# A change to a kernel

A Trainium2 kernel in Tile. Each change is traced through the code before it is run; then its result is given, and at the end why.

## The inputs

From the reference program:

~~~python
D_MODEL = 1024
BATCH = 1
SEQ = 256
DEPTH = 2
N_HEADS_A = 8
HEAD_DIM_A = 64
KV_LATENT = 256
IDX_HEADS = 8
IDX_DIM = 64
TOPK_MAX = 256
Q_BLOCK = 128
SSM_D_INNER = 1024
SSM_HEADS = 16
SSM_HEAD_DIM = SSM_D_INNER // SSM_HEADS
SSM_GROUPS = 2
SSM_STATE = 128
SSM_CONV = 4
SSM_CHUNK = 128
SC_WIDTH = D_MODEL
SC_CONV = 3
D_FF = -(-8 * D_MODEL // (3 * 256)) * 256
EPS = 1e-6
A_SIZES = (N_HEADS_A * HEAD_DIM_A, KV_LATENT, IDX_HEADS * IDX_DIM, IDX_DIM, IDX_HEADS)
B_SIZES = (SSM_D_INNER, SSM_D_INNER + 2 * SSM_GROUPS * SSM_STATE, SSM_HEADS)
D_IN_EVEN = sum(A_SIZES) + sum(B_SIZES)
D_OUT_EVEN = N_HEADS_A * HEAD_DIM_A + SSM_D_INNER
DEPTH_2 = 1
HEAD_DIM = 64
FOX_HEADS = 8
SWA_HEADS = 8
SWA_KV_HEADS = 2
SWA_GROUP = SWA_HEADS // SWA_KV_HEADS
WINDOW = 128
ROPE_THETA = 10000.0
N_GROUPS = 8
EXPERTS_PER_GROUP = 8
N_EXPERTS = N_GROUPS * EXPERTS_PER_GROUP
TOP_K = 2
D_EXPERT = D_MODEL // 2
MOE_BLOCK = 128
FOX_W = FOX_HEADS * HEAD_DIM
N_IN = sum(IN_SPLITS)
def setup_inputs(seed=0):
    out = dict(first_inputs(seed))
    for name, value in second_inputs(seed + 1).items():
        if name != "x":
            out[name + "_2"] = value
    return out
def setup_inputs(seed=0):
    import zlib
    import numpy as np
    out = dict(_drawn_inputs(seed))
    spreads = {}
    factors = {'l0_kv_norm': 5.283,
     'l1_ffn_norm': 3.944,
     'b_gate_2': 8.0,
     'attn_sinks_2': 5.156,
     'b_group_2': 8.0,
     'b_expert_2': 7.894,
     'l0_conv_b': 2.671,
     'l0_ssm_norm': 3.369}
    for name, (base, spread) in spreads.items():
        noise = np.random.default_rng([zlib.crc32(name.encode()), seed]).standard_normal(out[name].shape)
        drawn = base * np.exp(spread * noise) if base else spread * noise
        out[name] = __import__('jax').numpy.asarray(drawn.astype(out[name].dtype))
    for name, factor in factors.items():
        out[name] = (out[name] * factor).astype(out[name].dtype)
    return out
~~~

## The kernel

This version passes the check below. Parts that the changes do not touch are left out, as marked.

~~~python
from contextlib import ExitStack
import itertools
import numpy as np
import concourse.bass as bass
import concourse.tile as tile
from concourse import mybir
F32 = mybir.dt.float32
F32R = mybir.dt.float32r
BF16 = mybir.dt.bfloat16
I32 = mybir.dt.int32
AF = mybir.ActivationFunctionType
ALU = mybir.AluOpType
AX = mybir.AxisListType
PSUM = bass.MemoryType.PSUM
P = 128
T = 256
D = 1024
KT = D // P
DFF = 2816
NSTEP = DFF // 256
EPS = 1e-6
BIG = 2.0 ** 100
TAKEN = -3.0e38
# ... lines 24 to 35 stand in the diff
DBANK = "wk"
NLAST = 3
WIDE = range(4, NE - 2)
MAGIC = 1.5 * 2.0 ** 23
TWO_PI = (6.28125, 0.0019350051879882812, 2 * np.pi - 6.28125 - 0.0019350051879882812)
KEPT_COLS = [
    ("ident", 128), ("iota4", 128), ("rev", 8), ("g_ffn2", 8), ("g_fin2", 8), ("brout", 72),
# ... lines 43 to 67 left out
class Turn:
    units = HALVES
    def __init__(self, net, gain, head=None):
        self.net, self.gain = net, gain
# ... lines 72 to 74 left out
        self.ss = net.sm.tile([P, 2], F32, tag="ss", name="ss")
    def part(self, b, cols):
        net, nc = self.net, self.net.nc
        k0, k1 = (c // P for c in cols)
        ps = net.flip(b, range(k0, k1))
# ... lines 80 to 82 left out
        nc.scalar.activation(self.xh[:, ks, dst], xg, AF.Copy)
# ... lines 84 to 86 left out
    def done(self, b):
        self.net.square(self.ss, b)
    def rstd(self):
        return self.net.rstd_of(self.net.sm, self.ss, 2, D, "rstd")
class FinalTurn(Turn):
    def __init__(self, net):
        super().__init__(net, net.gain2)
        self.ss2 = net.sm.tile([P, 2], F32, tag="ss", name="ss2")
    def done(self, b):
        super().done(b)
        x = self.net.x[:, b]
        self.net.nc.vector.tensor_tensor(x, x, self.net.fn, op=ALU.mult)
        self.net.square(self.ss2, b)
class Routing:
# ... lines 101 to 103 left out
    def __init__(self, net):
        self.net, mp = net, net.moe
# ... lines 106 to 108 left out
        net.keys = mp.tile([P, 2, 2], F32, name="keys")
        net.rstd3 = mp.tile([P, 2], F32, name="rstd3")
        self.ss = mp.tile([P, 2], F32, name="ss3")
        self.lg = mp.tile([P, 2, 72], F32, name="lg")
        self.xT = [mp.tile([P, KT, P], F32, tag="xe", name="xT3", bufs=2) for _ in range(2)]
        self.ps = {}
    def part(self, b, cols):
        net, nc = self.net, self.net.nc
        k0, k1 = (c // P for c in cols)
        ps = net.flip(b, range(k0, k1))
        if b:
            nc.vector.tensor_copy(self.xT[b][:, k0:k1], ps)
        else:
            nc.scalar.copy(self.xT[b][:, k0:k1], ps)
    def use(self, b, cols):
        net, nc = self.net, self.net.nc
        if not cols[0]:
            self.ps[b] = net.wk()
        for k in range(cols[0] // P, cols[1] // P):
            self.last = nc.tensor.matmul(self.ps[b][:, :72], self.xT[b][:, k], self.wr[:, k],
                                         start=k == 0, stop=k == KT - 1)
    def done(self, b):
        net, nc = self.net, self.net.nc
        net.square(self.ss, b)
        rstd = net.rstd_of(net.moe, self.ss[:, b:b + 1], 1, D, net.rstd3[:, b:b + 1])
        nc.vector.scalar_tensor_tensor(self.lg[:, b], self.ps[b][:, :72], rstd, net.c("brout"),
                                       op0=ALU.mult, op1=ALU.add)
class Net:
# ... lines 137 to 139 left out
        self.ringslot = None
# ... lines 141 to 143 left out
    def c(self, name, a=0, b=None):
        cst, (o, w) = next((t, at[name]) for t, at in ((self.kept, KO), (self.cst, DO), (self.cst0, LO)) if name in at)
        return cst[:, o + a:o + (w if b is None else b)]
# ... lines 147 to 149 left out
    def chunk(self, src, n=1024):
# ... lines 151 to 164 left out
        mm(ps, sh, mh, start=start, stop=False, **kw)
        mm(ps, sh, ml, start=False, stop=False, **kw)
        mm(ps, sl, mh, start=False, stop=stop, **kw)
    def acc(self):
        return self.psA.tile([P, 512], F32, tag="acc", name="acc")
    def wk(self):
        return self.psB.tile([P, 512], F32, tag="wk", name="wk")
    def btype(self, srcs, xh, xl, first=None, ps=None):
        ps = self.acc() if ps is None else ps
# ... lines 174 to 179 left out
    def wide(self, ps, h3, l3, xx):
# ... lines 181 to 201 left out
        ps = self.wk()
        for i, col in enumerate(cols):
            self.nc.tensor.matmul(ps[:, i * P:(i + 1) * P], col.to_broadcast([P, P]), self.c("ident"),
                                  start=True, stop=True)
        self.nc.scalar.copy(dst, ps[:, :n * P])
    def out_chunk(self, src, accs, yh, yl, kt, first):
        hi, lo = self.chunk(src)
        for b in range(2):
            for half in range(2):
                sl = slice(half * 512, half * 512 + 512)
                self.mm3(accs[b][half], yh[:, kt, b * P:b * P + P], yl[:, kt, b * P:b * P + P],
                         hi[:, sl], lo[:, sl], first, False)
    def residual(self, accs, b, cols, scale=None):
        nc, (c0, c1) = self.nc, cols
# ... lines 216 to 220 left out
    def out_last(self, srcs, ys, accs, first, turn, scale=None, loaded=None):
        parts = [self.chunk(src) for src in srcs]
# ... lines 223 to 225 left out
        for b in range(2):
            for cols in units[b]:
                half, n, sl = cols[0] // 512, 0, slice(*cols)
# ... lines 229 to 252 left out
    def square(self, ss, b):
        junk = self.xt.tile([P, D], BF16, tag="xg", name="junk", bufs=2)
        self.nc.scalar.activation(junk, self.x[:, b], AF.Square, accum_out=ss[:, b:b + 1])
    def flip(self, b, ks):
        ps = self.wk()
        for i, k in enumerate(ks):
            self.nc.tensor.transpose(ps[:, i * P:i * P + P], self.x[:, b, k * P:k * P + P], self.c("ident"))
# ... lines 260 to 266 left out
        nc.vector.tensor_tensor(rest, ps, b[0], op=ALU.subtract)
# ... lines 268 to 273 left out
    def rows(self, rstd):
        rb = self.sm.tile([P, T], F32, tag="rb", name="rb")
        self.row_of([rstd[:, 0:1], rstd[:, 1:2]], rb)
        return rb
# ... lines 278 to 280 left out
    def attend(self, pool, b, qT, kT, v, vcol, mask, oh, ol, bias=None, sinks=None):
# ... lines 282 to 298 left out
        def softmax(hs, rows, ps):
# ... lines 300 to 305 left out
            pt = pool.tile([P, 2, T], F32, tag="at_p", name="at_p", bufs=4)
            for j in range(2):
                nc.scalar.activation(pt[:, j, :ns], ps[:, j, :ns], AF.Exp, bias=mx[:, 1, j:j + 1], scale=0.125,
                                     accum_out=mx[:, 2, j:j + 1])
# ... lines 310 to 324 left out
                        nc.tensor.transpose(tp[:, i * P:i * P + P], pt[:, j, s * P:s * P + P], self.c("ident"))
# ... lines 326 to 342 left out
    def begin(self, ctx, dense):
# ... lines 344 to 351 left out
        self.sm = dense.enter_context(tc.tile_pool(name="small", bufs=2))
# ... lines 353 to 363 left out
        nc.vector.tensor_scalar(self.negI, self.c("ident"), -BIG, None, op0=ALU.mult)
# ... lines 365 to 371 left out
    def layer0(self, turn):
        tc, nc, d = self.tc, self.nc, self.d
        with ExitStack() as ctx:
# ... lines 375 to 387 left out
            for q in range(4):
                if q % 2 == 0:
                    xr = self.ring.tile([P, 1024], F32, tag="raw", name="xr")
                sl = slice(q % 2 * 512, q % 2 * 512 + 512)
                nc.sync.dma_start(xr[:, sl], d["xT"][:, q * 512:q * 512 + 512])
                g0.append(self.chunk(d["l0_g0"][q], 2 * NG0))
                for k in range(2 * q, 2 * q + 2):
                    g, src = ga[:, k:k + 1], xr[:, (k % 4) * T:(k % 4) * T + T]
# ... lines 396 to 403 left out
            ss = self.sm.tile([P, 2], F32, tag="ss", name="ss")
            self.square(ss, 0)
            junk = self.xt.tile([P, D], BF16, tag="xg", name="junk", bufs=2)
            nc.vector.scalar_tensor_tensor(junk, self.x[:, 1], 1.0, self.x[:, 1], op0=ALU.mult, op1=ALU.mult,
                                           accum_out=ss[:, 1:2])
# ... lines 409 to 423 left out
            with tc.tile_pool(name="dsa", bufs=1) as dp:
# ... lines 425 to 440 left out
                for b in range(2):
# ... lines 442 to 447 left out
                    junk = self.xt.tile([P, D], BF16, tag="xg", name="junk", bufs=2)
# ... lines 449 to 494 left out
                for b in range(2):
# ... lines 496 to 498 left out
                    first = True
                    for q4 in range(2):
# ... lines 501 to 505 left out
                        for hs, _, ps in pairs:
                            rl = dp.tile([P, 2, T], F32, tag="rl", name="rl", bufs=2)
                            nc.scalar.activation(rl[:, :, :ns], ps[:, :, :ns], AF.Relu)
                            for j, h in enumerate(hs):
                                if first:
                                    nc.vector.tensor_scalar(sc, prev, -BIG, None, op0=ALU.mult)
                                    first = False
# ... lines 513 to 526 left out
                conv, cbt, decays, gate = self.mamba_in(xh, xl, rb2, xs, zs, bc, cb, eb)
# ... lines 528 to 542 left out
        ps = self.wk()
# ... lines 544 to 550 left out
        ps = self.wk()
# ... lines 552 to 557 left out
    def mamba_in(self, xh, xl, rb2, xs, zs, bc, cb, eb):
# ... lines 559 to 581 left out
        def gate(q):
# ... lines 583 to 602 left out
    def mamba(self, ctx, xs, zs, cb, dt, decays, yah, yal, turn):
        tc, nc, d, cv = self.tc, self.nc, self.d, self.cv
        mp = ctx.enter_context(tc.tile_pool(name="mam", bufs=1))
# ... lines 606 to 612 left out
                    nc.tensor.transpose(ps[:, i * P:i * P + P], xs[:, g * 4 + i, b * P:b * P + P], self.c("ident"))
# ... lines 614 to 619 left out
        ss = mp.tile([P, 4], F32, name="ssg")
# ... lines 621 to 652 left out
        def project(c0, uh, ul, k0, scale, turn=None):
# ... lines 654 to 669 left out
        nc.scalar.activation(e, t, AF.Exp, scale=-1.0)
# ... lines 671 to 692 left out
    def ffn(self, turn, w, nxt):
        tc, nc, d = self.tc, self.nc, self.d
        with tc.tile_pool(name="ffn", bufs=2) as fp:
# ... lines 696 to 719 left out
            def up(i):
                src = d[w + "_gu_b"]
                s = fp.tile([P, 2, T], F32, tag="s", name="s")
                h = fp.tile([P, 2, T], F32, tag="h", name="h")
                self.btype2(s, src[4 * i:4 * i + 2], turn.xx, self.wk)
                nc.vector.tensor_tensor(s, s, rb2, op=ALU.mult)
                nc.scalar.activation(s, s, AF.Silu)
                self.btype2(h, src[4 * i + 2:4 * i + 4], turn.xx, self.wk)
                nc.vector.tensor_tensor(h, h, s, op=ALU.mult)
                return h
            if w == "l0":
                self.angles(fp)
            else:
                self.fn = fp.tile([P, D], F32, name="fn", bufs=1)
# ... lines 734 to 742 left out
            last = step(new)
# ... lines 744 to 747 left out
    def layer1(self, turn, nxt):
        tc, nc, d = self.tc, self.nc, self.d
        with tc.tile_pool(name="l1", bufs=2) as lp:
# ... lines 751 to 819 left out
    def mixer(self, turn):
        tc, nc, d = self.tc, self.nc, self.d
        gates_pool = tc.tile_pool(name="b2", bufs=1)
        with gates_pool as gp:
            oh = [gp.tile([P, 4, T], F32R, name=f"oh{i}") for i in range(2)]
            ol = [gp.tile([P, 4, T], F32R, name=f"ol{i}") for i in range(2)]
            gates = [gp.tile([P, KT, T], F32, name=f"gate{i}") for i in range(2)]
            with tc.tile_pool(name="att2", bufs=1) as ap:
                xh, xl = turn.xh, turn.xl
                r1, ss = turn.rstd(), turn.ss2
                rr = self.sm.tile([P, 2], F32, tag="rr", name="rr")
                nc.vector.tensor_tensor(rr, r1, r1, op=ALU.mult)
                nc.vector.tensor_tensor(ss, ss, rr, op=ALU.mult)
                r2 = self.rstd_of(self.sm, ss, 2, D, "r2")
                nc.vector.tensor_tensor(rr, r1, r2, op=ALU.mult)
                rb = self.rows(rr)
# ... lines 836 to 840 left out
                for b in range(2):
# ... lines 842 to 844 left out
                    nc.scalar.activation(qk[:, b, 512:], ps[b][:, 8:136], AF.Copy, scale=r)
                    nc.scalar.activation(vs[:, b], ps[b][:, 136:264], AF.Copy, scale=r)
# ... lines 847 to 864 left out
                for b in range(2):
                    nc.scalar.activation(qk[:, b, :512], ps[b], AF.Copy, scale=rr[:, b:b + 1])
# ... lines 867 to 878 left out
                    for i in range(4):
                        nc.tensor.transpose(tp[:, i * P:i * P + P], ro[:, i * P:i * P + P], self.c("ident"))
                    nc.scalar.copy(qsT[:, :, b * P:b * P + P], tp.rearrange("p (a t) -> p a t", a=4))
                    tp = self.wk()
                    for i in range(2):
                        for par in range(2):
                            nc.tensor.matmul(tp[par * 64:par * 64 + 64, i * P:i * P + P],
                                             ro[:, 512 + i * 64:576 + i * 64], self.c("ident"), start=True, stop=True)
                    nc.scalar.copy(ksT[:, :, b * P:b * P + P], tp[:, :256].rearrange("p (a t) -> p a t", a=2))
                for b in range(2):
                    self.attend(ap, b, qsT, lambda h, rows: ksT[rows, h // 4], vs, lambda h: (h // 4) * 64,
# ... lines 890 to 898 left out
                for b in range(2):
                    nc.scalar.activation(vf[:, b], ps[b], AF.Copy, scale=rr[:, b:b + 1])
# ... lines 901 to 903 left out
                for b in range(2):
                    self.attend(ap, b, qT, lambda h, rows: kT[rows, h // 2], vf, lambda h: h * 64,
                                self.m_causal if b else self.m_causal[:, P:], oh[0], ol[0], bias=bias)
            for b in range(2):
                nc.scalar.activation(self.x[:, b], self.x[:, b], AF.Copy, scale=r1[:, b:b + 1])
# ... lines 909 to 918 stand in the diff
                for m in range(2):
                    nc.scalar.activation(g[:, m], g[:, m], AF.Sigmoid,
                                         bias=self.c("bgate", 2 * i + m, 2 * i + m + 1))
            mm = self.xt.tile([P, KT, 2, T], F32R, tag="xx", name="mm")
            mh, ml = (mm[:, :, i] for i in range(2))
# ... lines 924 to 930 stand in the diff
                        ps = self.wk()
                        for m in range(2):
                            c0 = m * P
                            for k in range(4):
                                self.mm3(ps[:, m * T:m * T + T], h3[:, k, c0:c0 + P], l3[:, k, c0:c0 + P],
                                         oh[s][:, k], ol[s][:, k], k == 0, k == 3)
                        g = gates[s][:, 4 * i + 2 * j:4 * i + 2 * j + 2]
                        nc.vector.tensor_tensor(g, ps.rearrange("p (m t) -> p m t", m=2), g, op=ALU.mult)
                for j in range(2):
                    sl = slice(4 * i + 2 * j, 4 * i + 2 * j + 2)
                    g = gates[0][:, sl]
                    nc.vector.tensor_tensor(g, g, gates[1][:, sl], op=ALU.add)
                    nc.scalar.activation(mh[:, sl], g, AF.Copy)
                    nc.vector.tensor_tensor(ml[:, sl], g, mh[:, sl].bitcast(F32), op=ALU.subtract)
# ... lines 945 to 948 left out
        turn = Routing(self)
        last = range(8 - NLAST, 8)
        self.out_last([d["b2_out"][c] for c in last], [(mh, ml, c) for c in last], accs, False, turn,
# ... lines 952 to 982 stand in the diff
        for b in range(2):
            self.nc.vector.match_replace(out[:, b], top[:, b], v[:, b], TAKEN)
        return out
    def route(self, rp, lg):
# ... lines 987 to 992 left out
        sel = rp.tile([P, 2, 8], F32, name="rsel")
# ... lines 994 to 1002 left out
        self.busy(self.x[:, 0, :256], 2, top.rearrange("p b j -> p (b j)"))
# ... lines 1004 to 1015 left out
        ps = self.wk()
# ... lines 1017 to 1024 left out
    def gates(self, rp):
        nc = self.nc
        lg, gm, grp, sel, top, ex, og4, eb = self.chosen
# ... lines 1028 to 1031 left out
        for b in range(2):
            nc.scalar.activation(eg[:, b], lg[:, b, :8], AF.Exp, bias=ng[:, b:b + 1], accum_out=sg[:, b:b + 1])
# ... lines 1034 to 1065 left out
        ps = self.wk()
# ... lines 1067 to 1072 left out
        nc.vector.tensor_scalar(thr, thr, ps[:NE, 0:1], 0.0, op0=ALU.is_lt, op1=ALU.add, accum_out=more)
        nc.vector.tensor_copy(more16, more)
        ps = self.wk()
# ... lines 1076 to 1091 left out
    def gather(self, pool, dest, sel, n):
        nc = self.nc
        g = self.c("g_ffn2")
        rows = pool.tile([P, 512], F32, tag="rows", name="rows", bufs=1)
        if n == 32:
            ps = self.wk()
            for b in range(2):
                for c in range(4):
                    nc.tensor.matmul(ps[32 * c:32 * c + 32, :256], sel[:, b], self.x[:, b, 256 * c:256 * c + 256],
                                     start=b == 0, stop=b == 1, tile_position=(0, 32 * c))
            nc.scalar.copy(rows[:, :256], ps[:, :256])
            pt = self.wk()
            for h in range(2):
                nc.tensor.transpose(pt[:, h * P:h * P + P], rows[:, h * P:h * P + P], self.c("ident"))
            nc.vector.tensor_tensor(dest.rearrange("p (c h) n -> p h c n", h=2),
                                    pt[:, :256].rearrange("p (h c n) -> p h c n", h=2, c=4),
                                    g.rearrange("p (c h) -> p h c", h=2)[:, :, :, None].to_broadcast([P, 2, 4, n]),
                                    op=ALU.mult)
            return
        halves = []
        for i in range(2):
            ps = self.wk()
            for b in range(2):
                nc.tensor.matmul(ps[:n], sel[:, b], self.x[:, b, 512 * i:512 * i + 512], start=b == 0, stop=b == 1)
            halves.append(ps)
        for i in range(2):
            if i:
                rows = pool.tile([P, 512], F32, tag="rows", name="rows", bufs=1)
            nc.scalar.copy(rows[:n], halves[i][:n])
            pt = self.wk()
            for j in range(4):
# ... lines 1123 to 1154 stand in the diff
        ps = self.wk()
        for b in range(2):
            nc.tensor.transpose(ps[:, b * P:b * P + P], dg[:, b], self.c("ident"))
        dT = pool.tile([P, T], F32, tag="dT", name="dT", bufs=1)
        nc.scalar.copy(dT, ps[:, :T])
        return dT
    def combine(self, y, dT, cs=range(4), last=False):
        nc = self.nc
        for b in range(2):
            for c in cs:
                r = slice(32 * c, 32 * c + 32)
                nc.tensor.matmul(self.res[c][:, b * 256:b * 256 + 256], dT[r, b * P:b * P + P], y[r], start=False,
                                 stop=last and b == 1, tile_position=(32 * c, 0), skip_group_check=True)
    def combine4(self, y4, dT):
        for c in range(4):
            for b in range(2):
                self.nc.tensor.matmul(self.res[c][:, b * 256:b * 256 + 256], dT[:, b * P:b * P + P],
# ... lines 1172 to 1175 left out
                self.nc.vector.tensor_scalar(dest[:, b, 32 * i:32 * i + 32], self.c("iota4", 0, 32),
                                             self.rk[:, b, e + i:e + i + 1], factor(b, e + i),
                                             op0=ALU.is_equal, op1=ALU.mult)
# ... lines 1179 to 1220 stand in the diff
                if n < 4:
                    nc.vector.memset(dg, 0.0)
                self.picks(dg, e, n, lambda b, e: self.gt[:, b, e:e + 1])
                y4 = mp.tile([P, D], F32, tag="y4", name="y4", bufs=1)
                if n < 4:
                    nc.vector.memset(y4[32 * n:], 0.0)
            if last:
                dg = mp.tile([P, 2, P], F32, tag="dg", name="dg", bufs=1)
# ... lines 1229 to 1239 stand in the diff
            ps = self.wk()
            for k in range(4):
                for c in range(4):
                    self.down(ps, h, w2, k, c)
            for c in range(4):
                copy = nc.vector.tensor_copy if c % 2 else nc.scalar.copy
# ... lines 1246 to 1259 stand in the diff
    def busy(self, rhs, n, lhs=None):
        lhs = self.c("ident") if lhs is None else lhs
        ps = self.wk()[:lhs.shape[-1], :rhs.shape[-1]]
# ... lines 1263 to 1269 stand in the diff
        tc, nc, d = self.tc, self.nc, self.d
        ci = mp.tile([P, 1], F32, name="ci")
        nc.vector.memset(ci, 0.0)
        n = nc.values_load(self.nmore[0:1, 0:1], min_val=0, max_val=16,
                           skip_runtime_bounds_check_because="512 assignments hold at most 15 rounds past the first")
        with tc.If(n > 0), tc.For_i(0, n, 1):
# ... lines 1276 to 1278 left out
            nc.vector.tensor_scalar(ne, self.ends[0:1], ci[0:1], 0.0, op0=ALU.is_le, op1=ALU.add, accum_out=ef)
# ... lines 1280 to 1287 left out
            dg = mp.tile([P, 2, P], F32, name="mdg")
            tt = mp.tile([P, P], F32, name="mtt")
            for b in range(2):
# ... lines 1291 to 1294 left out
                nc.vector.tensor_scalar(dg[:, b], io, k1, self.pr[:, 0, b:b + 1], op0=ALU.is_equal, op1=ALU.mult)
                nc.vector.tensor_scalar(tt, io, k2, self.pr[:, 1, b:b + 1], op0=ALU.is_equal, op1=ALU.mult)
                nc.vector.tensor_tensor(dg[:, b], dg[:, b], tt, op=ALU.add)
            xe = mp.tile([P, 8, 32], F32, name="mxe")
            self.gather(mp, xe, sel, 32)
            ps = self.wk()
# ... lines 1301 to 1319 stand in the diff
                                         w[:, c % 2 * 256:c % 2 * 256 + 256], start=k == 0, stop=k == 3,
                                         tile_position=(0, 32 * c))
            y = mp.tile([P, D], F32, tag="y4", name="y", bufs=1)[:, :256]
            nc.vector.tensor_copy(y, ps[:, :256])
            self.combine(y, self.spread(mp, dg))
    def finish(self, mp, h, w2, dg, fn):
        nc = self.nc
        fn = fn.rearrange("p (c n) -> p c n", c=4)
# ... lines 1328 to 1372 stand in the diff
        net.outer = ctx
        with ExitStack() as dense:
            net.begin(ctx, dense)
            net.xt = dense.enter_context(tc.tile_pool(name="xt", bufs=1))
            with ExitStack() as bufs2:
                net.xt = bufs2.enter_context(tc.tile_pool(name="xt", bufs=1))
                with ExitStack() as accs:
                    net.psA = accs.enter_context(tc.tile_pool(name="psA", bufs=4, space=PSUM))
                    with ExitStack() as bufs:
                        net.ring = bufs.enter_context(tc.tile_pool(name="ring", bufs=6))
                        net.parts = bufs.enter_context(tc.tile_pool(name="parts", bufs=6))
# ... lines 1384 to 1386 left out
                        net.dump("x1f", net.x)
                        turn = net.layer1(turn, lambda: Turn(net, net.c("g_ffn1"), net.ffn_head("l1")))
                        net.dump("x1c", net.x)
# ... lines 1390 to 1402 stand in the diff
                with tc.issue_after(net.ranked.ins if c == 3 else rt.last.ins):
# ... lines 1404 to 1410 stand in the diff
    n = w.shape[1] // P
    return np.ascontiguousarray(w.reshape(KT, P, n, P).transpose(2, 1, 0, 3).reshape(n, P, 1024))
def a_tiles(w, m=512):
    n = w.shape[1] // m
    return np.ascontiguousarray(w.reshape(4, 2, P, n, m).transpose(3, 0, 2, 1, 4).reshape(4 * n, P, 2 * m))
def o_tiles(w):
    return np.ascontiguousarray(w.reshape(-1, P, 1024))
def kcols(g):
    return g.reshape(-1, P).T
def rep(v):
    return np.broadcast_to(v.reshape(1, -1), (P, v.size))
def layouts(i):
    f = np.float32
    d = {}
    d["x"] = np.ascontiguousarray(i["x"].reshape(2, P, D).transpose(1, 0, 2))
    d["xT"] = np.ascontiguousarray(i["x"].reshape(T, KT, P).transpose(2, 1, 0).reshape(P, KT * T))
# ... lines 1427 to 1430 left out
    cst = {
        "ident": np.eye(P, dtype=f), "tri": (k <= l).astype(f), "stri": (k < l).astype(f),
# ... lines 1433 to 1439 left out
        "convw": i["l0_conv_w"].reshape(4, 12, P).transpose(2, 1, 0).reshape(P, 48),
# ... lines 1441 to 1443 left out
        "c1w": i["l1_conv_w"].reshape(3, 8, P).transpose(2, 1, 0).reshape(P, 24),
        "g_ffn1": kcols(i["l1_ffn_norm"]), "g_attn2": kcols(i["attn_norm_2"][0]),
        "g_final": kcols(i["final_norm"]), "bgate": kcols(i["b_gate_2"][0].reshape(-1)),
# ... lines 1447 to 1453 left out
    for name, cols in (("kept", KEPT_COLS), ("cst", DENSE_COLS), ("cst0", L0_COLS)):
        d[name] = np.ascontiguousarray(np.concatenate([cst[n].reshape(P, w) for n, w in cols], 1), dtype=f)
    d["g_attn0"] = np.ascontiguousarray(kcols(i["l0_attn_norm"]))
# ... lines 1457 to 1461 left out
    d["w_ukv"] = np.ascontiguousarray(np.stack(
        [i["l0_w_uk"].transpose(2, 0, 1).reshape(2, P, 512), i["l0_w_uv"].transpose(1, 0, 2).reshape(2, P, 512)]
    ).transpose(2, 0, 1, 3).reshape(P, 2048))
    d["l0_out"] = o_tiles(i["l0_out_w"])
    for n in ("l0", "l1"):
        gu = np.concatenate([i[n + "_w_gate"].reshape(D, NSTEP, 256), i[n + "_w_up"].reshape(D, NSTEP, 256)], 2)
        d[n + "_gu"], d[n + "_gu_b"] = a_tiles(gu[:, 0]), b_tiles(gu[:, 1:].reshape(D, -1))
# ... lines 1469 to 1472 left out
    d["pos"] = np.ascontiguousarray(i["positions_2"].reshape(2, P).T)
# ... lines 1474 to 1479 left out
    d["b2_proj"] = np.concatenate(
        [np.ascontiguousarray(i[n][0].reshape(4, P, 4, 256).transpose(2, 1, 0, 3).reshape(4, P, 1024))
         for n in ("w_proj_fox_2", "w_proj_swa_2")], 0)
# ... lines 1483 to 1494 stand in the diff
    from concourse.bass_utils import run_bass_kernel_spmd
    arrays = layouts({n: np.asarray(a) for n, a in inputs.items()})
    nc = bacc.Bacc("TRN2", target_bir_lowering=False, num_devices=1, dynamic_dma_scratch_size=1024)
    d = {n: nc.dram_tensor(f"in_{n}", a.shape, mybir.dt.from_np(a.dtype), kind="ExternalInput").ap()
         for n, a in arrays.items()}
    out = nc.dram_tensor("out_y", (T, D), F32, kind="ExternalOutput").ap()
    with tile.TileContext(nc) as tc:
        build(tc, d, out)
    r = run_bass_kernel_spmd(nc, [{f"in_{n}": np.ascontiguousarray(a) for n, a in arrays.items()}], core_ids=[0])
    return r.results[0]["out_y"].reshape(1, T, D)
~~~

## The check

Each version is built for the chip and then run in the instruction-level simulator with its race detector on. The run must end, and the outputs must be finite and agree with the reference within bounds. A version can fail by a data race, a semaphore race, a deadlock, NaN or inf, wrong values, a read of memory that it has not written, or a refusal by the build. The simulator fills memory that was never written with NaN and refuses most reads of bytes that still belong to an earlier tile. Tile gives a tile its slot at its first write; tiles of one tag take their slots in the order in which the code first writes them, while other ready work may be reordered; a deadlock over slots is found when the kernel is built.

## Change 1, to the kernel above

~~~diff
--- before.py
+++ after.py
@@ -24,12 +24,6 @@
 NEVER = 3.0e38
 TOPK = 64
 NE = 64
-NEARLY = 4
-NMID = 7
-NRING = 8
-NMID2 = 9
-NLATE1 = 10
-NSLOT = 11
 HURRY = 40
 NWARM = 20
 ORDER = "c4 c5 b0 b1 c6 a0 c7 c8 a1 c9 d0 d1 z0 z1 z2 z3"
@@ -909,10 +903,10 @@
             self.dump("x2", self.x)
             for i in range(8):
                 if i == 5:
-                    mid = self.open_slots("mid", range(NEARLY, NMID), False)
+                    mid = self.open_slots("mid", (2, 5))
                 if i in (5, 7):
-                    n = NEARLY + (i - 5) // 2
-                    self.slot(n, mid[n])
+                    w = (i - 5) // 2
+                    self.slot(2, w, mid[2][:, 4096 * w:4096 * w + 4096])
                 g = gates[i // 4][:, (i % 4) * 2:(i % 4) * 2 + 2]
                 self.btype2(g, d["b2_gl"][2 * i:2 * i + 2], turn.xx, self.acc)
                 nc.vector.tensor_tensor(g, g, rb2, op=ALU.mult)
@@ -924,7 +918,7 @@
             for i in range(2):
                 for s in range(2):
                     if i == 0 and s == 1:
-                        self.slot(NMID - 1, mid[NMID - 1])
+                        self.slot(0, 2, mid[5])
                     for j in range(2):
                         hi, lo = self.chunk(d["b2_proj"][4 * s + 2 * i + j])
                         h3, l3 = (t.rearrange("p (k n) -> p k n", k=4) for t in (hi, lo))
@@ -952,31 +946,43 @@
                       loaded=self.late_slots)
         self.dump("x3", self.x)
         return turn
-    def slot(self, i, t=None):
-        s = i % NSLOT
-        if t is None:
-            t = self.slots[s].tile([P, 4096], F32, tag=f"w{s}", name=f"w{s}")
-        e, w = divmod(i, 3)
-        parts = 4 if i == 3 * NE - 1 else 1
+    def slot(self, e, w, t):
+        src = self.d["wb"][e] if w == 2 else self.d["wa"][e, :, 4096 * w:4096 * w + 4096]
+        parts = 4 if (e, w) == (NE - 1, 2) else 1
         n = 4096 // parts
         for c in range(parts):
-            self.nc.sync.dma_start(t[:, c * n:c * n + n], self.d["wx"][e, w, :, c * n:c * n + n])
-        self.pieces[i] = t
+            self.nc.sync.dma_start(t[:, c * n:c * n + n], src[:, c * n:c * n + n])
+        self.pieces[e, w] = t
+    def first(self, e):
+        s = e % 4
+        if s == 3:
+            for w in range(2):
+                self.slot(e, w, self.slots[3 + w].tile([P, 4096], F32, tag=f"w{3 + w}", name=f"w{3 + w}"))
+            return
+        if e == 4:
+            for w in range(2):
+                self.slot(e, w, self.whole[:, 4096 * w:4096 * w + 4096])
+            return
+        t = self.slots[s].tile([P, 8192], F32, tag=f"w{s}", name=f"w{s}")
+        self.nc.sync.dma_start(t, self.d["wa"][e])
+        for w in range(2):
+            self.pieces[e, w] = t[:, 4096 * w:4096 * w + 4096]
+    def second(self, e):
+        s = 5 + e % 3
+        self.slot(e, 2, self.slots[s].tile([P, 4096], F32, tag=f"w{s}", name=f"w{s}"))
     def open_moe(self):
         self.moe = self.outer.enter_context(self.tc.tile_pool(name="moe", bufs=1, side="right", reuse_waits="tile"))
         self.wr = self.moe.tile([P, KT, 72], F32, name="wr")
         self.nc.sync.dma_start(self.wr, self.d["w_rout"])
     def late_slots(self):
-        self.open_slots("mid2", range(NMID, NRING))
-        self.slot(NRING, self.ringslot)
-    def open_slots(self, name, ids, now=True):
+        self.slot(1, 2, self.open_slots("mid2", (6,))[6])
+        self.slot(2, 2, self.ringslot)
+    def open_slots(self, name, ids):
         pool = self.outer.enter_context(self.tc.tile_pool(name=name, bufs=1, side="right", reuse_waits="tile"))
         tiles = {}
         for i in ids:
             self.slots[i] = pool
-            tiles[i] = pool.tile([P, 4096], F32, tag=f"w{i}", name=f"w{i}")
-            if now:
-                self.slot(i, tiles[i])
+            tiles[i] = pool.tile([P, 8192 if i < 3 else 4096], F32, tag=f"w{i}", name=f"w{i}")
         return tiles
     def take(self, pool, v, top, name):
         out = pool.tile([P, 2, 8], F32, name=name)
@@ -1123,32 +1129,29 @@
                 nc.tensor.transpose(pt[:, j * n:j * n + n], rows[:n, j * P:j * P + P], self.c("ident")[:n, :n])
             nc.vector.tensor_tensor(dest[:, 4 * i:4 * i + 4], pt[:, :4 * n].rearrange("p (j n) -> p j n", j=4),
                                     g[:, 4 * i:4 * i + 4, None].to_broadcast([P, 4, n]), op=ALU.mult)
-    def activate(self, pool, ps):
+    def keep(self, pool, ps, wide):
+        a = pool.tile([P, 512], F32, tag="a", name="a", bufs=1)
+        a = a[:64] if wide else a[:, :256]
+        self.nc.scalar.copy(a, ps[:64] if wide else ps[:, :256])
+        return a
+    def activate(self, pool, a, wide):
         nc = self.nc
-        a = pool.tile([P, 512], F32, tag="a", name="a", bufs=1)[:, :256]
-        nc.scalar.copy(a, ps[:, :256])
         pt = self.wk()
-        for hf in range(2):
-            nc.tensor.transpose(pt[:, hf * P:hf * P + P], a[:, hf * P:hf * P + P], self.c("ident"))
-        p5 = pt[:, :256].rearrange("p (f g n) -> p f g n", f=2, g=2)
-        sl = pool.tile([P, 2, 64], F32, tag="sl", name="sl", bufs=2)
-        nc.scalar.activation(sl, p5[:, :, 0], AF.Silu)
-        h = pool.tile([P, 2, 64], F32, tag="h", name="h", bufs=2)
-        nc.vector.tensor_tensor(h, p5[:, :, 1], sl, op=ALU.mult)
-        return h
-    def activate2(self, pool, ps):
-        nc = self.nc
-        a = pool.tile([P, 512], F32, tag="a", name="a", bufs=1)[:64]
-        nc.scalar.copy(a, ps[:64])
-        pt = self.wk()
-        for k in range(4):
-            nc.tensor.transpose(pt[:, k * 64:k * 64 + 64], a[:, k * P:k * P + P], self.c("ident")[:64, :64])
-        p4 = pt[:, :256].rearrange("p (c f g n) -> p g f c n", c=2, f=2, g=2)
         sl = pool.tile([P, 2, 64], F32, tag="sl", name="sl", bufs=2)
         h = pool.tile([P, 2, 64], F32, tag="h", name="h", bufs=2)
-        s4, h4 = (t.rearrange("p f (c n) -> p f c n", c=2) for t in (sl, h))
-        nc.scalar.activation(s4, p4[:, 0], AF.Silu)
-        nc.vector.tensor_tensor(h4, p4[:, 1], s4, op=ALU.mult)
+        if wide:
+            for k in range(4):
+                nc.tensor.transpose(pt[:, k * 64:k * 64 + 64], a[:, k * P:k * P + P], self.c("ident")[:64, :64])
+            p4 = pt[:, :256].rearrange("p (c f g n) -> p g f c n", c=2, f=2, g=2)
+            gate, up = p4[:, 0], p4[:, 1]
+            so, ho = (t.rearrange("p f (c n) -> p f c n", c=2) for t in (sl, h))
+        else:
+            for hf in range(2):
+                nc.tensor.transpose(pt[:, hf * P:hf * P + P], a[:, hf * P:hf * P + P], self.c("ident"))
+            p5 = pt[:, :256].rearrange("p (f g n) -> p f g n", f=2, g=2)
+            gate, up, so, ho = p5[:, :, 0], p5[:, :, 1], sl, h
+        nc.scalar.activation(so, gate, AF.Silu)
+        nc.vector.tensor_tensor(ho, up, so, op=ALU.mult)
         return h
     def spread(self, pool, dg):
         nc = self.nc
@@ -1179,42 +1182,37 @@
     def experts(self):
         tc, nc, d = self.tc, self.nc, self.d
         mp = self.moe2
-        h1 = {}
+        xes = {}
         def gather(e, n, xe):
             sel = mp.tile([P, 2, P], F32, tag="sel", name="sel", bufs=1)[:, :, :32 * n]
             self.picks(sel, e, n, lambda b, e: self.rstd3[:, b:b + 1])
             self.gather(mp, xe, sel, 32 * n)
-        def up(e):
-            h1[e] = ps = self.wk()
-            w13 = [self.pieces.pop(3 * e + w) for w in range(2)]
-            if e in WIDE:
-                for j in range(8):
-                    for c in range(2):
-                        o = c * 2048 + (j % 4) * 512
-                        nc.tensor.matmul(ps[32 * c:32 * c + 32], xe[:, j, e % 4 * 32:e % 4 * 32 + 32],
-                                         w13[j // 4][:, o:o + 512], start=j == 0, stop=j == 7,
-                                         tile_position=(0, 32 * c))
-                return
-            for j in range(8):
-                for c in range(4):
-                    o = (c // 2) * 2048 + (j % 4) * 512 + (c % 2) * 256
-                    nc.tensor.matmul(ps[32 * c:32 * c + 32, :256], xe[:, j, e % 4 * 32:e % 4 * 32 + 32],
-                                     w13[j // 4][:, o:o + 256], start=j == 0, stop=j == 7,
-                                     tile_position=(0, 32 * c))
-        for e in range(NE):
-            last = e == NE - 1
+        def rows(e):
             if e % 4 == 0:
-                xe = self.moe.tile([P, 8, P], F32, tag="xe", name="xe", bufs=2)
+                xes[e // 4] = xe = self.moe.tile([P, 8, P], F32, tag="xe", name="xe", bufs=2)
                 if e:
                     gather(e, 4, xe)
                 else:
                     gather(0, 1, xe[:, :, :32])
-            if e not in h1:
-                up(e)
-            if e == 0:
-                gather(1, 3, xe[:, :, 32:])
-                self.gates(self.rt)
-            w2 = self.pieces.pop(3 * e + 2)
+        def up(e):
+            ps = self.wk()
+            xe = xes[e // 4]
+            w13 = [self.pieces.pop((e, w)) for w in range(2)]
+            wide = e in WIDE
+            m = 512 if wide else 256
+            for j in range(8):
+                for c in range(1024 // m):
+                    o = c * m // 512 * 2048 + j % 4 * 512 + c * m % 512 if not wide else c * 2048 + j % 4 * 512
+                    nc.tensor.matmul(ps[32 * c:32 * c + 32, :m], xe[:, j, e % 4 * 32:e % 4 * 32 + 32],
+                                     w13[j // 4][:, o:o + m], start=j == 0, stop=j == 7, tile_position=(0, 32 * c))
+            return ps
+        rows(0)
+        a = self.keep(mp, up(0), False)
+        gather(1, 3, xes[0][:, :, 32:])
+        self.gates(self.rt)
+        for e in range(NE):
+            last = e == NE - 1
+            h = self.activate(mp, a, e in WIDE)
             if e % 4 == 0:
                 n = min(4, NE - 1 - e)
                 dg = mp.tile([P, 2, P], F32, tag="dg", name="dg", bufs=1)
@@ -1229,11 +1227,14 @@
                 for b in range(2):
                     nc.vector.tensor_scalar(dg[:, b], self.c("iota4"), self.rk[:, b, e:e + 1],
                                             self.gt[:, b, e:e + 1], op0=ALU.is_equal, op1=ALU.mult)
-            h = (self.activate2 if e in WIDE else self.activate)(mp, h1[e])
-            if e == 0:
-                up(1)
-            if e == NE - 2:
-                self.busy(h.rearrange("p f n -> p (f n)"), 8)
+            else:
+                rows(e + 1)
+                a = self.keep(mp, up(e + 1), e + 1 in WIDE)
+                if e == 0:
+                    self.first(4)
+                if e + 5 < NE:
+                    self.first(e + 5)
+            w2 = self.pieces.pop((e, 2))
             if last:
                 self.finish(mp, h, w2, dg, fn)
                 break
@@ -1246,14 +1247,12 @@
                 copy(y4[32 * (e % 4):32 * (e % 4) + 32, 256 * c:256 * c + 256], ps[32 * c:32 * c + 32, :256])
             if e % 4 == 3 or e == NE - 2:
                 self.combine4(y4, self.spread(mp, dg))
-            for i2 in range(3 * e, 3 * e + 3):
-                if i2 + NSLOT < 3 * NE:
-                    self.slot(i2 + NSLOT)
+            if e + 3 < NE:
+                self.second(e + 3)
             if e == NE // 2 - 1:
                 self.further(mp)
-            if e == NE - 3:
-                s = (3 * NE - NSLOT) % NSLOT
-                fn = self.slots[s].tile([P, 4096], F32, tag=f"w{s}", name="fn2")[:, :D]
+            if e == NE - 4:
+                fn = self.slots[0].tile([P, 8192], F32, tag="w0", name="fn2")[:, :D]
                 for half in range(2):
                     g = self.c("g_fin2", 4 * half, 4 * half + 4)
                     self.row_of([g[:, k:k + 1] for k in range(4)], fn[:, half * 512:half * 512 + 512])
@@ -1263,7 +1262,7 @@
         for _ in range(n):
             self.nc.tensor.matmul(ps, lhs, rhs, start=True, stop=True)
     def down(self, ps, h, w2, k, c):
-        o = c * 1024 + k * 256
+        o = k * 1024 + c * 256
         self.nc.tensor.matmul(ps[32 * c:32 * c + 32, :256], h[:, k % 2, (k // 2) * 32:(k // 2) * 32 + 32],
                               w2[:, o:o + 256], start=k == 0, stop=k == 3, tile_position=(0, 32 * c))
     def further(self, mp):
@@ -1301,19 +1300,20 @@
             for j in range(8):
                 for i in range(2):
                     w = mp.tile([P, 512], F32, tag="mw", name="mw")
-                    src = d["wx"][bass.ds(r, 1), j // 4].rearrange("e p n -> p (e n)")
-                    o = i * 2048 + j % 4 * 512
+                    src = d["wa"][bass.ds(r, 1)].rearrange("e p n -> p (e n)")
+                    o = j // 4 * 4096 + i * 2048 + j % 4 * 512
                     nc.sync.dma_start(w, src[:, o:o + 512])
                     for c in (2 * i, 2 * i + 1):
                         nc.tensor.matmul(ps[32 * c:32 * c + 32, :256], xe[:, j], w[:, c % 2 * 256:c % 2 * 256 + 256],
                                          start=j == 0, stop=j == 7, tile_position=(0, 32 * c))
-            h = self.activate(mp, ps)
+            h = self.activate(mp, self.keep(mp, ps, False), False)
             ps = self.wk()
             for k in range(4):
-                src = d["wx"][bass.ds(r, 1), 2].rearrange("e p (c k n) -> p (e c) k n", c=4, k=4)
+                src = d["wb"][bass.ds(r, 1)].rearrange("e p n -> p (e n)")
                 for i in range(2):
                     w = mp.tile([P, 512], F32, tag="mw", name="mw")
-                    nc.sync.dma_start(w.rearrange("p (c n) -> p c n", c=2), src[:, 2 * i:2 * i + 2, k])
+                    o = k * 1024 + i * 512
+                    nc.sync.dma_start(w, src[:, o:o + 512])
                     for c in (2 * i, 2 * i + 1):
                         nc.tensor.matmul(ps[32 * c:32 * c + 32, :256],
                                          h[:, k % 2, (k // 2) * 32:(k // 2) * 32 + 32],
@@ -1328,45 +1328,31 @@
         os = [self.moe.tile([P, 4, 256], F32, tag="xe", name="o", bufs=2) for _ in range(2)]
         ss = mp.tile([P, 2, 4], F32, name="ssf")
         s2 = mp.tile([P, 2], F32, name="s2f")
+        dT = self.spread(mp, dg)
+        ps = self.wk()
+        for k in range(4):
+            for c in range(4):
+                self.down(ps, h, w2, k, c)
         y = mp.tile([P, D], F32, tag="y4", name="y", bufs=1)[:, :256]
-        dT = self.spread(mp, dg)
-        res = [[self.res[c][:, b * 256:b * 256 + 256] for b in range(2)] for c in range(4)]
-        def down(c0, c1):
-            ps = self.wk()
-            for k in range(4):
-                for c in range(c0, c1):
-                    self.down(ps, h, w2, k, c)
-            nc.vector.tensor_copy(y[32 * c0:32 * c1], ps[32 * c0:32 * c1, :256])
-        def add(c0, c1):
-            self.combine(y, dT, range(c0, c1), True)
-            for c in range(c0, c1):
-                for b in range(2):
-                    junk = mp.tile([P, 256], BF16, tag="junkf", name="junkf", bufs=2)
-                    nc.scalar.activation(junk, res[c][b], AF.Square, accum_out=ss[:, b, c:c + 1])
-                if c < 3:
-                    for b in range(2):
-                        nc.vector.tensor_tensor(os[b][:, c], res[c][b], fn[:, c], op=ALU.mult)
-        down(0, 3)
-        down(3, 4)
-        add(0, 3)
-        add(3, 4)
+        nc.vector.tensor_copy(y, ps[:, :256])
+        self.combine(y, dT, last=True)
+        for c in range(4):
+            c2 = (c + 2) % 4
+            for b in range(2):
+                nc.vector.tensor_tensor(os[b][:, c2], self.res[c2][:, b * 256:b * 256 + 256], fn[:, c2], op=ALU.mult)
+            for b in range(2):
+                junk = mp.tile([P, 256], BF16, tag="junkf", name="junkf", bufs=2)
+                nc.scalar.activation(junk, self.res[c][:, b * 256:b * 256 + 256], AF.Square,
+                                     accum_out=ss[:, b, c:c + 1])
         nc.vector.tensor_reduce(s2, ss, axis=AX.X, op=ALU.add)
         r = self.rstd_of(mp, s2, 2, D, "rf")
-        def scale(b, c0, c1):
-            o = os[b][:, c0:c1]
-            if b:
-                nc.scalar.activation(o, o, AF.Copy, scale=r[:, 1:2])
+        for i, (b, c) in enumerate(((0, 0), (1, 0), (0, 2), (1, 2))):
+            o = os[b][:, c:c + 2].rearrange("p c n -> p (c n)")
+            if i == 1:
+                nc.scalar.activation(o, o, AF.Copy, scale=r[:, b:b + 1])
             else:
-                nc.vector.tensor_scalar(o, o, r[:, 0:1], None, op0=ALU.mult)
-        for c0 in (0, 2):
-            for b in range(2):
-                if c0:
-                    scale(b, 2, 3)
-                    nc.vector.scalar_tensor_tensor(os[b][:, 3], res[3][b], r[:, b:b + 1], fn[:, 3],
-                                                   op0=ALU.mult, op1=ALU.mult)
-                else:
-                    scale(b, 0, 2)
-                nc.sync.dma_start(self.out[b * P:b * P + P, 256 * c0:256 * c0 + 512], os[b][:, c0:c0 + 2].rearrange("p c n -> p (c n)"))
+                nc.vector.tensor_scalar(o, o, r[:, b:b + 1], None, op0=ALU.mult)
+            (nc.scalar if b else nc.sync).dma_start(self.out[b * P:b * P + P, 256 * c:256 * c + 512], o)
 def build(tc, d, out, dbg=None):
     net = Net(tc, d, out, dbg)
     with ExitStack() as ctx:
@@ -1390,13 +1376,17 @@
                         turn = net.ffn(turn, "l1", lambda: FinalTurn(net))
                     net.pieces, net.slots = {}, {}
                     net.parts = bufs2.enter_context(tc.tile_pool(name="parts2", bufs=3, reuse_waits="tile"))
-                    net.open_slots("early", range(NEARLY))
-                    net.ringslot = net.open_slots("ringslot", [NRING], False)[NRING]
+                    for e, t in net.open_slots("early", range(2)).items():
+                        for w in range(2):
+                            net.slot(e, w, t[:, 4096 * w:4096 * w + 4096])
+                        if e == 0:
+                            net.whole = t
+                    net.ringslot = net.open_slots("ringslot", (7,))[7]
                     net.turns = itertools.cycle(range(4))
                     rt = net.mixer(turn)
                 psR = ctx.enter_context(tc.tile_pool(name="psR", bufs=1, space=PSUM))
                 net.res = [psR.tile([P, 512], F32, name=f"res{c}") for c in range(4)]
-            net.open_slots("late1", range(NMID2, NLATE1))
+            net.slot(3, 0, net.open_slots("late1", (3,))[3])
             net.rt = ctx.enter_context(tc.tile_pool(name="rt", bufs=1, side="right", reuse_waits="tile"))
             net.route(net.rt, rt.lg)
             for c in range(4):
@@ -1404,7 +1394,7 @@
                     tc.nc.tensor.matmul(net.res[c].rearrange("p (b n) -> p b n", b=2), net.c("ident"),
                                         net.x[:, :, 256 * c:256 * c + 256], start=True, stop=False,
                                         skip_group_check=True)
-        net.open_slots("late", range(NLATE1, NSLOT))
+        net.slot(3, 1, net.open_slots("late", (4,))[4])
         net.moe2 = ctx.enter_context(tc.tile_pool(name="moe2", bufs=1, side="right", reuse_waits="tile"))
         net.experts()
 def b_tiles(w):
@@ -1483,12 +1473,13 @@
     d["b2_out"] = o_tiles(i["w_out_2"][0])
     wr = np.concatenate([i["w_group_2"][0], i["w_expert_2"][0]], 1)
     d["w_rout"] = np.ascontiguousarray(wr.reshape(KT, P, 72).transpose(1, 0, 2))
-    wx = d["wx"] = np.empty((NE, 3, P, 4096), f)
+    wa = d["wa"] = np.empty((NE, P, 8192), f)
     for w in range(2):
         for k, n in enumerate(("w1_2", "w3_2")):
             rows = i[n][0].reshape(NE, 8, P, 512)[:, 4 * w:4 * w + 4].transpose(0, 2, 1, 3)
-            wx[:, w, :, 2048 * k:2048 * k + 2048] = rows.reshape(NE, P, 2048)
-    wx[:, 2] = i["w2_2"][0].reshape(NE, 4, P, 4, 256).transpose(0, 2, 3, 1, 4).reshape(NE, P, 4096)
+            o = 4096 * w + 2048 * k
+            wa[:, :, o:o + 2048] = rows.reshape(NE, P, 2048)
+    d["wb"] = np.ascontiguousarray(i["w2_2"][0].reshape(NE, 4, P, 1024).transpose(0, 2, 1, 3)).reshape(NE, P, 4096)
     return d
 def kernel(**inputs):
     import concourse.bacc as bacc
~~~

### Trace

1. The hunks, in the diff's order.
 - Constants: `NEARLY` to `NSLOT` are removed.
 - Mixer: `mid` now opens slots 2 and 5, and expert 2's w0/w1 and expert 0's w2 are loaded there.
 - Slot code: `slot(e, w, t)`, `first`, `second`, `late_slots` and `open_slots`. Tags w0 to w2 are 8192 floats wide and w3 to w7 are 4096. `pieces` is keyed by `(e, w)`.
 - `activate`/`activate2` become `keep` (writes tag `a`, bufs=1) plus `activate` (reads it; PSUM tag `wk`, tags `sl`, `h`).
 - `experts`: `rows`, `up` and `keep` for expert e+1 run inside iteration e. `fn2` moves to slot 0 at e=60.
 - `down` and `further`: w2 is indexed as `k * 1024 + c * 256`; `further` reads `wa`/`wb` and calls `keep` and `activate`.
 - `finish`: one down pass, one combine, reordered multiplies and squares, outputs on two queues.
 - `build`: slots early, ringslot, late1 and late. `layouts`: `wa`, `wb`.

2. Space. Before there were 11 slots of 16 KiB, 176 KiB in all. Now there are 3 of 32 KiB and 5 of 16 KiB, also 176 KiB. Each pool keeps its size: early 64, ringslot 16, mid 48, mid2 16, late1 16, late 16. This closes.

3. Do the first pieces exist before they are popped?
 - Early gives (0,0), (0,1), (1,0), (1,1).
 - The mixer gives (2,0) at i=5 and (2,1) at i=7, from the halves `mid[2][:, 4096 * w:4096 * w + 4096]`, then (0,2) in `mid[5]`.
 - `late_slots` gives (1,2) in slot 6 and (2,2) in the ringslot tile, slot 7. Late1 and late give (3,0) and (3,1).
 - (3,2) comes from `self.second(e + 3)` at e=0, slot 5+0, whose tenant (0,2) has been popped and read by then.
 All are written under the names that are popped.

4. The slot rotation of `first`.
 - e=0: `up(1)` is issued, then `first(4)` writes the two halves of `self.whole`, the same tile as expert 0's, after `up(0)` has read it. `first(5)` takes a new tile in w1 after `up(1)`.
 - e=1: `up(2)`, then `first(6)` in w2. e=2: `up(3)`, then `first(7)` in w3 and w4.
 - e=3: `up(4)` reads `whole` for the last time, then `first(8)` takes w0.
 - Middle, e=31: `up(32)`, then `first(36)` in w0, which expert 32 held.
 - End: `e + 5 < NE` stops at e=58 with `first(63)`. At e=60 `fn2` takes w0, whose last reader is `up(60)` at e=59.
 - `second(63)` at e=60 uses 5+63%3=5, the slot of (60,2), read just before.
 Every reuse follows its last reader in the code, so the slots close.

5. Layouts. `wa` puts w at 4096·w, gate/up at 2048·k, then j%4 blocks of 512.
 - Non-wide `up`: with m=256 and c=3 the offset is 1·2048+(j%4)·512+256, the second half of the `w3` block. Wide: c·2048+(j%4)·512.
 - `wb[e, p, k*1024 + n]` is read at `k * 1024 + c * 256`, and in `further` at `k * 1024 + i * 512` with `c % 2 * 256`.
 - In `further` the w13 offset `j // 4 * 4096 + i * 2048 + j % 4 * 512` names the same block.
 The values agree.

6. `keep` and `activate` agree on width: `keep` gets `e + 1 in WIDE`, and the next iteration's `activate` gets `e in WIDE` for the same expert. WIDE is 4 to 61. At e=3 expert 4 is kept as `a[:64]`, and at e=4 four transposes of 64 rows read it. Expert 62 is kept as `a[:, :256]` and read by two transposes. This closes.

7. Does tag `a` with one slot hold through the new pipeline? In an ordinary iteration, `activate(mp, a, ...)` reads a_e first (the transposes into `pt`), and then `a = self.keep(mp, up(e + 1), ...)` writes a_{e+1}. The single slot is released before the next first write. At e=0 this is a_0 read, then a_1 written. It closes wherever nothing else uses the tag between the `keep` and the next `activate`.

8. What lies between them? The rest of the iteration does, and at e = NE // 2 - 1 = 31 that includes `self.further(mp)`. There `mp` is `self.moe2`, the pool that `keep` uses in `experts`. By then, in iteration 31, `a_32 = keep(mp, up(32), True)` has been written and takes the only slot of `a`. Its only readers are the transposes in `activate(mp, a, True)` of iteration 32, after `further` in the code.
 Inside `further`'s loop stands `h = self.activate(mp, self.keep(mp, ps, False), False)`. That `keep` makes a new tile with `tag="a"`, `bufs=1` in the same pool, and its first write is `nc.scalar.copy(a, ps[:, :256])`. It needs the slot that a_32 holds, and a_32 is not released until iteration 32 has read it.

9. Could the reads of a_32 be moved ahead of `further`? They are transposes into `pt = self.wk()`, and are the first writes of that `wk` tile. Tiles of one tag get their first writes in code order, so `pt` comes after the `wk` tiles of `further`: its up product, the `pt` of its own `activate`, and its down product. The second of these is first written by transposes that read the blocked `a`. The copy into `a` thus waits for the release of a_32, that release waits for iteration 32's transposes, and those wait for `wk` tiles that follow the blocked copy. That is a closed cycle.
 The conditional adds to it: `with tc.If(n > 0), tc.For_i(0, n, 1):` is scheduled as a discrete unit, so iteration 32's work cannot be interleaved into it. The cycle does not depend on n at run time, because slots are assigned when the kernel is built.

10. Did the earlier version have this? There, `a` was made and consumed within `activate`, and across `further` no tile of tag `a` was live: expert 32's `up` ran in iteration 32. Only the split into `keep` and `activate`, with `up` one expert ahead, leaves a_32 live across the call.

11. Other tags across `further`. `y4` for experts 28 to 31 is read by `combine4` at `e % 4 == 3`, before the call, so `further`'s `y` can take that slot. `xe` for group 8 is filled by `rows(32)`, and `further` uses `mxe`, so there is no clash. `dT` is read by the same `combine4`. `sl` and `h` have two buffers, and expert 31's `h` is read by `down` before the call. Only `a` clashes.

12. `finish`. `os` takes both `xe` slots after `up(63)` at e=62. All eight blocks of `os` are written by the `c2` loop before scaling. Squares by ScalarE and multiplies by VectorE work on different `res` banks at each c, c against (c+2)%4. Where they meet on a bank across iterations, Tile orders same-bank pairs; the Trainium skill's PSUM page makes such an unordered overlap an error. Each output DMA follows the scaling of its own half. This closes.

13. Weighing. Addresses, layouts, piece names and the w-slot rotation hold. The one fault is certain on every schedule: at e=31 a_32 holds the single slot of `a`, while the `keep` in `further` needs it before the code that frees it. The build's slot allocation is expected to report a deadlock before any value is computed.

Verdict before the run: it deadlocks (chance of passing: 4 in 100).

### Result

The version deadlocked.

~~~text
DeadlockException: Deadlock detected!
Tile sel_11210 (needed by I-11211, InstTensorScalarPtr from kernel.py::1179) is waiting for a slot of tag 'sel' (without tag= or offset=, a tile's tag is its name) of pool 'moe2' (bufs=1); all of that tag's slots are held by sel_10941.
Tile dg_11038 (needed by I-11039, InstTensorScalarPtr from kernel.py::1179) is waiting for a slot of tag 'dg' (without tag= or offset=, a tile's tag is its name) of pool 'moe2' (bufs=1); all of that tag's slots are held by dg_10769.
Tile a_10703 (needed by I-10575, BassTileConditionalBlock from kernel.py::1274) is waiting for a slot of tag 'a' (without tag= or offset=, a tile's tag is its name) of pool 'moe2' (bufs=1); all of that tag's slots are held by a_10526.
Tile w1_10798 (needed by I-10799, InstDMACopy from kernel.py::967) is waiting for a slot of tag 'w1' (without tag= or offset=, a tile's tag is its name) of pool 'early' (bufs=1); all of that tag's slots are held by w1_10335.
Tile w7_10821 (needed by I-10822, InstDMACopy from kernel.py::954) is waiting for a slot of tag 'w7' (without tag= or offset=, a tile's tag is its name) of pool 'ringslot' (bufs=1); all of that tag's slots are held by w7_10411.
Tile w2_10851 (needed by I-10852, InstDMACopy from kernel.py::967) is waiting for a slot of tag 'w2' (without tag= or offset=, a tile's tag is its name) of pool 'mid' (bufs=1); all of that tag's slots are held by w2_10388.
Tile w5_10874 (needed by I-10875, InstDMACopy from kernel.py::954) is waiting for a slot of tag 'w5' (without tag= or offset=, a tile's tag is its name) of pool 'mid' (bufs=1); all of that tag's slots are held by w5_10466.
Tile w3_10904 (needed by I-10905, InstDMACopy from kernel.py::954) is waiting for a slot of tag 'w3' (without tag= or offset=, a tile's tag is its name) of pool 'late1' (bufs=1); all of that tag's slots are held by w3_10441.
[cut]
~~~

## Trying a fix

Steps 8 and 9 found this fault. The message's `a_10703`, needed by the conditional block `I-10575`, is the `keep` in `further`; the holder `a_10526` is expert 32's kept product. The queued `sel`, `dg` and `w` tiles are later work. The message is cut.

~~~diff
--- before.py
+++ after.py
@@ -1130,6 +1130,6 @@
             nc.vector.tensor_tensor(dest[:, 4 * i:4 * i + 4], pt[:, :4 * n].rearrange("p (j n) -> p j n", j=4),
                                     g[:, 4 * i:4 * i + 4, None].to_broadcast([P, 4, n]), op=ALU.mult)
-    def keep(self, pool, ps, wide):
-        a = pool.tile([P, 512], F32, tag="a", name="a", bufs=1)
+    def keep(self, pool, ps, wide, tag="a"):
+        a = pool.tile([P, 512], F32, tag=tag, name="a", bufs=1)
         a = a[:64] if wide else a[:, :256]
         self.nc.scalar.copy(a, ps[:64] if wide else ps[:, :256])
@@ -1307,5 +1307,5 @@
                         nc.tensor.matmul(ps[32 * c:32 * c + 32, :256], xe[:, j], w[:, c % 2 * 256:c % 2 * 256 + 256],
                                          start=j == 0, stop=j == 7, tile_position=(0, 32 * c))
-            h = self.activate(mp, self.keep(mp, ps, False), False)
+            h = self.activate(mp, self.keep(mp, ps, False, "rows"), False)
             ps = self.wk()
             for k in range(4):
~~~

The `keep` in `further` now takes the one slot of `rows`, the same 512 floats in `moe2`, so no space is added. The `gather` for expert 32 and the one inside `further` have both transposed their `rows` before it, and the next `gather` follows the block. `a` of expert 32 can stay live. Left-out lines of `further` and an error of values that the deadlock hid remain the risks. Chance of passing: 85 in 100.

The patched version passed the check.

The run confirms that the build no longer deadlocks and that the values agree in the simulator; the patched version was not run on a chip. The patch cures the fault: `a` of expert 32 stays live across the block, and the one-ahead pipeline is kept whole. The `gather` inside `further` already takes the slot of `rows` in the same conditional block, which is scheduled as a unit, so expert 36's `gather` came after that block before the patch too. A tag of its own in `further` was another place to mend, if the 2 KiB per partition of a `[P, 512]` F32 tile are free.

## Why change 1 failed

The rule that decides the case is that tiles of one tag are first written in the order in which the code writes them, and that a slot is freed only after the last use of its holder. The check's own description states the order. Before the change, `activate` made and read its tile of tag `a` in one call, so none was live when `further` ran.

On a chip. The build stops while the instructions are being ordered, so no program exists and nothing reaches a chip.

The trace in hindsight. Steps 8 to 10 decided it, and the message confirms the tag, the pool and the conditional block. Step 9's list of the `wk` tiles of `further` leaves out those of its `gather` and `spread`, which changes nothing in the cycle. The counts recompute: 3·32+5·16 = 176 KiB, `second(63)` takes slot 5, and `first(63)` is issued at e = 58. Step 9's `wk` ordering agrees with the code, though the printed part of the message lists no `wk` wait. Nothing after the build ran in the failing version; the patched version keeps the same slot rotation and `finish`, so its pass bears out steps 4, 5 and 12 in the simulator only, and of step 5 the offsets in `further` only if its loop ran.

To carry over. When a tile's write and its last use are moved apart, check everything placed between them, including a call made on a single iteration, for tiles of the same tag and pool. The tiles of that tag that must be live at once may not outnumber its buffers; with one buffer, a single further tile is too many.
